# A change to a kernel

A Trainium2 kernel in raw Bass. Each change is traced through the code before it is run; then its result is given, and at the end why.

## The inputs

From the reference program:

~~~python
D_MODEL = 2048
BATCH = 1
SEQ = 256
DEPTH = 2
D_MIX = D_MODEL
HEAD_DIM = 128
N_HEADS_A = 8
N_HEADS_B = 8
D_A = N_HEADS_A * HEAD_DIM
D_B = N_HEADS_B * HEAD_DIM
IDX_HEADS = 16
IDX_DIM = 64
TOPK_MAX = 256
Q_BLOCK = 128
RET_CHUNK = 128
N_BUCKETS = 32
MAX_EXACT = 16
MAX_DISTANCE = 128
ROPE_BASE = 10000.0
EPS = 1e-6
IN_SIZES = (D_A, HEAD_DIM, HEAD_DIM, D_A, IDX_HEADS * IDX_DIM, IDX_DIM, IDX_HEADS, D_B, D_B, D_B, D_B)
N_IN = 2 * D_A + 2 * HEAD_DIM + IDX_HEADS * IDX_DIM + IDX_DIM + IDX_HEADS + 4 * D_B
DEPTH_2 = 1
PLE_DIM = 256
D_CONV = D_MODEL // 2
CONV_K = 3
D_REC = D_MODEL // 2
HG_HEAD_DIM = 128
HG_HEADS = D_REC // HG_HEAD_DIM
HG_VDIM = D_REC // HG_HEADS
CHUNK = 64
LB_FLOOR = 1e-30
IN_SPLITS = [D_CONV, D_CONV, D_CONV, D_CONV,
             D_REC, D_REC, D_REC, D_REC,
             D_MODEL, D_MODEL]
IN_COLS = sum(IN_SPLITS)
_drawn_inputs = setup_inputs
def setup_inputs(seed=0):
    out = dict(first_inputs(seed))
    for name, value in second_inputs(seed + 1).items():
        if name != "x":
            out[name + "_2"] = value
    return out
def setup_inputs(seed=0):
    import zlib
    import numpy as np
    out = dict(_drawn_inputs(seed))
    spreads = {}
    factors = {'q_norm_gain': 8.0,
     'k_norm_gain': 8.0,
     'ret_norm_gain': 4.968,
     'norm_mix_g_2': 4.236,
     'hg_norm_g_2': 64.0,
     'ple_norm_g_2': 64.0,
     'final_norm_g_2': 7.743,
     'p_2': 8.0,
     'w_ple_gate_2': 8.0,
     'w_ple_proj_2': 8.0}
    for name, (base, spread) in spreads.items():
        noise = np.random.default_rng([zlib.crc32(name.encode()), seed]).standard_normal(out[name].shape)
        drawn = base * np.exp(spread * noise) if base else spread * noise
        out[name] = __import__('jax').numpy.asarray(drawn.astype(out[name].dtype))
    for name, factor in factors.items():
        out[name] = (out[name] * factor).astype(out[name].dtype)
    return out
~~~

## The kernel

This version passes the check below. Parts that the changes do not touch are left out, as marked.

~~~python
from contextlib import ExitStack, contextmanager
import math
import numpy as np
import concourse.bass as bass
from concourse import mybir
F32 = mybir.dt.float32
F32R = mybir.dt.float32r
BF16 = mybir.dt.bfloat16
I32 = mybir.dt.int32
U8 = mybir.dt.uint8
ALU = mybir.AluOpType
ACT = mybir.ActivationFunctionType
# ... lines 13 to 94 left out
class Seen:
# ... lines 96 to 102 left out
    def ahead(self, n):
        v = self.next(n)
        self.n -= n
        return v
# ... lines 107 to 117 left out
def build(nc, x, c, positions, rel_bias, norm_gain, w_mod, b_mod, w_in, q_norm_gain, k_norm_gain, ret_norm_gain,
# ... lines 119 to 121 left out
    with ctx:
# ... lines 123 to 284 left out
        qt_ready = sem("qt_ready")
# ... lines 286 to 296 left out
        rqk_turned = sem("rqk_turned")
        rqt_ready = sem("rqt_ready")
        rs_ready = sem("rs_ready")
        rst_ready = sem("rst_ready")
        ret_out = sem("ret_out")
        ret_taken = sem("ret_taken")
        ret_var = sem("ret_var")
        ret_root = sem("ret_root")
        yb_ready = sem("yb_ready")
        act_acc = sem("act_acc")
        lb_stats = sem("lb_stats")
        lb_exp = sem("lb_exp")
        lbc_ready = sem("lbc_ready")
        hg_in = sem("hg_in")
        hg_turned = sem("hg_turned")
        hg_sig = sem("hg_sig")
        hg_f = sem("hg_f")
        hg_ln = sem("hg_ln")
        hg_w = sem("hg_w")
        hg_b = sem("hg_b")
        hg_d1 = sem("hg_d1")
        hg_d2 = sem("hg_d2")
        hg_x1 = sem("hg_x1")
        hg_x2 = sem("hg_x2")
        hg_rstd = sem("hg_rstd")
        hg_a = sem("hg_a")
        hg_at = sem("hg_at")
        hg_axr = sem("hg_axr")
        hg_o = sem("hg_o")
        hg_ss = sem("hg_ss")
        hg_y = sem("hg_y")
        cv_in = sem("cv_in")
        cv_turned = sem("cv_turned")
        cv_u = sem("cv_u")
        cv_pad = sem("cv_pad")
        cv_y = sem("cv_y")
        ya_hi = sem("ya_hi")
        ya_lo = sem("ya_lo")
        p_landed = sem("p_landed")
        fin_g = sem("fin_g")
        fin_ready = sem("fin_ready")
        s_out = sem("s_out")
        x_rows = x[0].rearrange("(m p) d -> p m d", p=P)
        out_rows = out[0].rearrange("(m p) d -> p m d", p=P)
        def ktiles(w):
            return w.rearrange("(k p) n -> p k n", p=P)
        wm = [ktiles(w_mod[l]) for l in range(DEPTH)]
        wi = [ktiles(w_in[l]) for l in range(DEPTH)]
        wo = [ktiles(w_out[l]) for l in range(DEPTH)]
        wi2 = ktiles(w_in_2[0])
        wa2, wb2, wo2 = ktiles(w_a_out_2[0]), ktiles(w_b_out_2[0]), ktiles(w_o_2[0])
        wg2, wp2 = ktiles(w_ple_gate_2[0]), ktiles(w_ple_proj_2[0])
        def full(w):
            return lambda j, col, n: w[:, 4 * j:4 * j + 4, ds(col, n)]
        def two(j, col, n):
            return (wb2 if j < 2 else wa2)[:, 4 * (j % 2):4 * (j % 2) + 4, ds(col, n)]
        REC, GATES = 4096, 8192
        W2_PARTS = [(REC, 2), (REC + 1024, 4), (REC + 3072, 2), (GATES, 8)]
        CG, BG, XA, ZA = 0, 1024, 2048, 3072
        CONV_PAIRS = [(CG, BG), (XA, ZA), (CG + CH, XA + CH), (BG + CH, ZA + CH)]
        def slots_of_chunks():
            plan, item, piece = [{}, {}], 0, 4 * 8
            for l in range(DEPTH):
                for k in range(NCH + 5):
                    rows, mods = [], {}
                    for j in range(4):
                        rows.append(item % RAW)
                        item += 1
                        if 2 * j + 1 in PIECES[l].get(k, ()):
                            mods[2 * j + 1] = piece // 4, piece % 4, item % RAW
                            item, piece = item + 1, piece + 1
                    plan[l][k] = rows, mods
                assert item % RAW == 0 and piece % 4 == 0
            return plan
        PLAN = slots_of_chunks()
        SUM_AT, TAKE_AT = {}, {}
        for l in range(DEPTH):
            for k in range(NCH + 5):
# ... lines 375 to 384 stand in the diff
        block = ctx.enter_context(nc.Block())
        @block.sync
        def _(sp):
            free = Seen(sp, raw_read)
            sp.dma_start(kst[:, :], consts).then_inc(s_const, 16)
            sp.dma_start(vcol[0:96, 0:P], b_mod.rearrange("l (k p) -> (l k) p", p=P)).then_inc(s_vec, 16)
            sp.dma_start(vcol[96:128, 0:P], norm_gain.rearrange("l (k p) -> (l k) p", p=P)).then_inc(s_vec, 16)
            for name, ap in (("c", c), ("norm_mix_g_2", norm_mix_g_2), ("hg_norm_g_2", hg_norm_g_2),
                             ("ple_norm_g_2", ple_norm_g_2), ("lb_param_2", lb_param_2),
                             ("ret_norm_gain", ret_norm_gain), ("q_norm_gain", q_norm_gain),
                             ("k_norm_gain", k_norm_gain)):
                o, k = V2[name]
                sp.dma_start(xn[o:o + k, 0, 0, :], ap.rearrange("l (k p) -> (l k) p", p=P)).then_inc(s_vec, 16)
            o, k = V2["conv_w_2"]
            sp.dma_start(xn[o:o + k, 0, 0, :], conv_w_2[0].rearrange("t (k p) -> (t k) p", p=P)).then_inc(s_vec, 16)
            sp.dma_start(scr[:, 5376:6016], levels.rearrange("p n t -> p (n t)")).then_inc(s_levels, 16)
            def pieces(src, col, n, width=CH, kts=4):
                for j in range(RAW):
                    sp.wait_ge(raw_read, free.next(2))
                    sp.dma_start(raw[:, j, 0:kts, 0:width], src(j, col, width)).then_inc(raw_landed[j], 16)
            with loop(sp, 8, {free: 8}) as i:
                pieces(full(wm[0]), i * CH, CH)
            def land(slot, src, width=CH):
                sp.wait_ge(raw_read, free.next(2))
                sp.dma_start(raw[:, slot, :, 0:width], src).then_inc(raw_landed[slot], 16)
            for l in range(DEPTH):
                for k, g in enumerate(CHUNKS + [NCH] + [0, 1, 2, 3]):
                    rows, mods = PLAN[l][k]
                    w, width = full(wi[l] if k <= NCH else wo[l]), TAIL if g == NCH else CH
                    for j in range(4):
                        land(rows[j], w(j, g * CH, width), width)
                        if 2 * j + 1 in mods:
                            n, q, slot = mods[2 * j + 1]
                            land(slot, full(wm[n // 12])(q, n % 12 * CH, CH))
            for col, n in W2_PARTS:
                with loop(sp, n, {free: 8}) as i:
                    pieces(full(wi2), col + i * CH, CH)
            for pair in CONV_PAIRS:
                for col in pair:
                    pieces(full(wi2), col, CH)
            with loop(sp, 4, {free: 8}) as i:
                pieces(two, i * CH, CH)
            with loop(sp, 4, {free: 8}) as i:
                pieces(full(wo2), i * CH, CH)
            with loop(sp, 4, {free: 8}) as i:
                pieces(full(wg2), i * CH, CH)
            for j in range(RAW):
                sp.wait_ge(raw_read, free.next(2))
                sp.dma_start(raw[:, j, 0:2, :], wp2[:, :, j * CH:(j + 1) * CH]).then_inc(raw_landed[j], 16)
            for m in range(M):
                sp.wait_ge(fin_ready, m + 1)
                sp.dma_start(out_rows[:, m, :], proj[:, m, 0:D]).then_inc(s_out, 16)
            sp.wait_ge(s_out, 16 * M)
        @block.tensor
        def _(pe):
            pe.sem_inc(split_used, SPL)
            pe.sem_inc(turned, 2)
            pe.sem_inc(mod_summed, 2)
            pe.sem_inc(qn_turned, 2)
            pe.sem_inc(hg_turned, 1)
            pe.sem_inc(cv_turned, 2)
            lo = Seen(pe, raw_read, 8)
            taken = Seen(pe, acc_taken)
            t_in, t_lo = Seen(pe, turn_in), Seen(pe, turn_lo)
            def gemm(turns, halves, group, width=CH, side=None, side_per=None, at=None, drain=True,
                     turning=None, turned_x=False, ready=None):
                def turn_pair(p):
                    for k in (2 * p, 2 * p + 1):
                        pe.wait_ge(turn_in, t_in.next())
                        pe.wait_ge(turn_lo, t_lo.next())
                        for m in range(M):
                            tr = pe.transpose(tps[:, k % 2, m * P:(m + 1) * P], xn[:, k % 2, m, :], ident)
                        tr.then_inc(turned, 1)
                assert turns == 1 or not at
                def body(t, first):
                    for x, (slot, kts) in enumerate(halves):
                        buf = x // group % 2
                        if ready and first:
                            ready(x)
                        if turned_x and first and x < 8:
                            t_lo.skip(2)
                            pe.wait_ge(turn_lo, t_lo.ahead(2))
                        if turning is not None and first and x < 8:
                            if x == 0 and turning == 0:
                                turn_pair(0)
                            if x < 7 and 2 * x + 2 >= turning:
                                turn_pair(x + 1)
                            if x == 7:
                                pe.wait_ge(turn_lo, t_lo.ahead(2))
                        if x % group == 0:
                            pe.wait_ge(acc_taken, taken.next())
                        pe.wait_ge(raw_read, lo.next())
                        for u, kt in enumerate(kts):
                            for m in range(M):
                                hi_m, lo_m = (a[:, kt, m * P:(m + 1) * P] for a in (ht_hi, ht_lo))
                                start, stop = x % group == 0 and u == 0, x % group == group - 1 and u == len(kts) - 1
                                o = acc[:, buf, m, 0:width]
                                pe.matmul(o, hi_m, w_hi[:, slot, u, 0:width], start=start, stop=False)
                                pe.matmul(o, hi_m, w_lo[:, slot, u, 0:width], start=False, stop=False)
                                mm = pe.matmul(o, lo_m, w_hi[:, slot, u, 0:width], start=False, stop=stop)
                        mm.then_inc(split_used, 1)
                        if at:
                            l, k = at[0], at[1] + x // 8
                            if x % 8 in PLAN[l][k][1]:
# ... lines 489 to 494 stand in the diff
                if drain:
                    pe.wait_ge(acc_taken, taken.ahead(2))
                per = {taken: len(halves) // group, lo: len(halves)}
                if turns == 1:
                    body(0, True)
                elif side or turning is not None:
                    body(0, True)
                    with loop(pe, turns - 1, {**per, **(side_per or {})}) as i:
                        body(i + 1, False)
                else:
                    with loop(pe, turns, per) as i:
                        body(i, False)
            def chunk_halves(n):
                return [(h % SPL, (2 * h, 2 * h + 1)) for h in range(8)] * n
            early = [0]
            def early_pair(p, source, wait):
                if p == 0:
                    early[0] = t_lo.n
                wait(p)
                for e in range(2):
                    pe.wait_ge(turn_lo, t_lo.ahead(0))
                    for m in range(M):
                        o = e * S + m * P
                        tr = pe.transpose(tps[:, p % 2, o:o + P], source(2 * p + e, m), ident)
                tr.then_inc(turned, 2)
                t_lo.skip(2)
            def early_side(at, source, wait):
                def side(t, x, first):
                    if at < x <= at + 6:
                        early_pair(x - at - 1, source, wait)
                return side
            def late_side(source, wait):
                def side(t, x, first):
                    if x == 3 or x == 4:
                        early_pair(x + 3, source, wait)
                return side
            def early_ready(x):
                if x < 8:
                    pe.wait_ge(turn_lo, early[0] + 2 * x + 4)
            def x_columns(k, m):
                return xres[:, m, k * P:(k + 1) * P]
            def turn(n):
                with loop(pe, n, {t_in: 2, t_lo: 2}):
                    for b in range(2):
                        pe.wait_ge(turn_in, t_in.next())
                        pe.wait_ge(turn_lo, t_lo.next())
                        for m in range(M):
                            tr = pe.transpose(tps[:, b, m * P:(m + 1) * P], xn[:, b, m, :], ident)
                        tr.then_inc(turned, 1)
            pe.wait_ge(s_vec, 16 * 11)
            pe.wait_ge(s_const, 16)
            pe.transpose(tps[:, 0, 0:P], vcol[:, 0:P], ident)
            pe.transpose(tps[:, 0, P:P + NV2], xn[0:NV2, 0, 0, :], ident[0:NV2, 0:NV2]).then_inc(vec_turned, 1)
            m_taken = Seen(pe, mod_taken)
            m_ready = Seen(pe, mod_ready)
            def mod_sums(src, b, parts=1):
                pe.wait_ge(mod_taken, m_taken.next())
                if parts == 1:
                    pe.wait_ge(mod_ready, m_ready.next())
                for j in range(4):
                    for e in range(parts):
                        mm = pe.matmul(tps[:, 1, j:j + 1], src[:, b, e, j * P:(j + 1) * P], ones,
                                       start=e == 0, stop=e == parts - 1)
                mm.then_inc(mod_summed, 1)
            def spread_keys(n):
                if n >= 2:
                    pe.wait_ge(spread_read, n - 1)
                w, g0 = (S, 2 * n) if n < 16 else (P, 4 * (n - 16))
                b_t = bucket_b[:, 0:S] if n < 16 else bucket_b[:, S:S + P]
                for e in range(CH // w):
                    at = P * (g0 + e)
                    mm = pe.matmul(key_cols[:, n % 2, e * w:(e + 1) * w], key_pick[:, at:at + P], b_t,
                                   start=True, stop=True)
                mm.then_inc(keys_spread, 1)
            def look_up(n):
                if n == 16:
                    pe.wait_ge(bias_ready, 1)
                pe.wait_ge(onehot_ready, n + 1)
# ... lines 573 to 606 left out
            qn, qtr, prb, ptr, yr = (Seen(pe, s) for s in (qn_ready, qt_ready, probs_ready, pt_ready, y_ready))
# ... lines 608 to 623 left out
            def index_start(t, x, first):
                if x == 12:
                    pe.wait_ge(acc_taken, taken.ahead(1))
# ... lines 627 to 651 left out
            def heads(t, x, first):
                if first and x == 0:
                    pe.wait_ge(kt_ready, ktt.next())
                    pe.wait_ge(mod_taken, m_taken.ahead(1))
                if x % 8 == 5:
                    pe.wait_ge(mod_taken, m_taken.ahead(1))
                for b in range(2):
# ... lines 659 to 663 left out
                    if x % 8 == 2:
                        pe.wait_ge(qt_ready, qtr.next())
# ... lines 666 to 681 left out
            def retention(l, u):
                p, n = u // 6, u % 6
                if u == 0 or u == 6:
                    pe.wait_ge(mod_taken, m_taken.ahead(1))
                for b in range(2):
# ... lines 687 to 694 left out
                    if n == 2:
                        if p == 0:
                            pe.wait_ge(y_ready, yr.ahead(2))
# ... lines 698 to 710 left out
            for l in range(DEPTH):
                pe.wait_ge(mod_taken, m_taken.ahead(1))
# ... lines 713 to 719 left out
                else:
                    gemm(2, chunk_halves(2), 8, side=heads, side_per={a: 4 for a in (qn, qtr, prb, ptr, yr)}, drain=False)
                gemm(1, chunk_halves(2), 8, at=(l, 12), side=lambda t, x, first: retention(l, x), drain=False)
                gemm(1, chunk_halves(1), 8, at=(l, 14), width=TAIL, side=lambda t, x, first: retention(l, 16 + x), drain=False)
                if l == 0:
                    pe.wait_ge(mod_taken, m_taken.ahead(1))
# ... lines 726 to 793 left out
            def conv_second(t, x, first):
                if x in (2, 3, 5, 6):
                    conv_turn((2, 3, 5, 6).index(x) % 2, gate=False)
                if 10 <= x < 14:
                    if x == 10:
                        pe.wait_ge(hg_y, 1 + NH)
                    for b in range(2):
                        col = 3072 + (2 * (x - 10) + b) * P
                        pe.wait_ge(cv_y, cy.ahead(1 + b))
# ... lines 803 to 806 left out
            def outputs_ready(x):
                if x < 4:
                    pe.wait_ge(turn_lo, t_lo.ahead(2) - 6 + 2 * x)
                else:
                    pe.wait_ge(ya_lo, 2 * x - 6)
            def last_gates(t, x, first):
                if first and (x == 1 or x == 3):
                    pe.wait_ge(turn_lo, t_lo.ahead(2))
# ... lines 815 to 847 left out
            pe.wait_ge(turn_lo, t_lo.ahead(2))
            gemm(1, [(j, (0, 1)) for j in range(4)], 1)
        @block.scalar
        def _(act):
# ... lines 852 to 869 left out
            def split(turns, nh, group, width=CH, halves=2, evac=None, side=None, side_per=None, at=None,
# ... lines 871 to 875 left out
                def body(t, first):
                    for x in range(nh):
                        j = x // halves % RAW
                        if at:
                            rows, mods = PLAN[at[0]][at[1] + x // 8]
                            j = rows[x % 8 // 2]
# ... lines 882 to 887 left out
                        if at and x % 8 in mods:
                            landed[mods[x % 8][2]].skip(16)
# ... lines 890 to 999 left out
            def to_proj(width=CH, func=ACT.Copy, base=0, step=CH, rows=False):
                def evac(g, b):
                    if rows:
# ... lines 1003 to 1006 left out
            for l in range(DEPTH):
# ... lines 1008 to 1057 left out
                def heads(t, x, first):
# ... lines 1059 to 1061 left out
                    if n == 4:
                        for b in range(2):
                            act.wait_ge(qn_turned, qnt.next())
                            act.activation(qt[:, b, :], tps[:, b, 0:S], ACT.Copy, scale=v2("q_norm_gain", l))\
                               .then_inc(qt_ready, 1)
# ... lines 1067 to 1169 left out
            for col, n in W2_PARTS:
                if col >= GATES:
                    evac = to_proj(func=ACT.Sigmoid, base=4096, rows=True)
                else:
                    evac = to_proj(func=ACT.Copy if col == REC + 1024 else ACT.Silu, base=col - REC, rows=True)
# ... lines 1175 to 1186 left out
                if x == 6:
                    act.wait_ge(cv_pad, 1)
                if x in (6, 9, 12, 15):
                    conv_in((x - 6) // 3 % 2)
            def conv_second(t, x, first):
                if x in (6, 7, 9, 10):
                    conv_in((6, 7, 9, 10).index(x) % 2)
                if x >= 14:
                    for k in (2 * x - 28, 2 * x - 27):
                        turn_tile(k, v2("hg_norm_g_2", k), None)
            def outputs(t, x, first):
                if first and x < 2:
                    for k in (2 * x + 4, 2 * x + 5):
                        turn_tile(k, v2("hg_norm_g_2", k), None)
                if first and x in (2, 3, 6, 7):
                    for k in range(2) if x == 2 else range(2, 4) if x == 3 else range(2 * x - 8, 2 * x - 6):
                        act.wait_ge(cv_y, 2 + (NH if k < 4 else NH - 4 + k + 1))
                        act.activation(ht_hi[:, NH + k, :], yp[:, k, :], ACT.Copy).then_inc(ya_hi, 1)
            def conv_evac(pair):
                def evac(g, b):
                    col = pair[g]
                    o = cg2[:, :, col:col + CH] if col < BG else proj[:, :, col - BG:col - BG + CH]
                    scaled_by_row(o, b, ACT.Silu if col >= ZA else ACT.Copy)
                return evac
            for pair, side in zip(CONV_PAIRS, (hgrn_end, None, conv_first, conv_second)):
                evac = conv_evac(pair)
                split(1, 16, 8, evac=evac, side=side, prior=prior, flush=False)
                prior = evac, 1
                ngroups += 2
            split(3, 8, 4, side=outputs, prior=prior)
            split(1, 8, 4, side=lambda t, x, first: early_tiles(x, 0, False))
            def last_inputs(t, x, first):
                early_tiles(x, None, True)
                if x == 10:
                    act.dma_start(proj[:, :, 6144:6400], p_2[0, 0].rearrange("(m p) d -> p m d", p=P))\
                       .then_inc(p_landed, 16)
                    act.dma_start(proj[:, 0, 4096:6144], final_norm_g_2.partition_broadcast(P)).then_inc(fin_g, 16)
            split(1, 16, 8, side=last_inputs)
            split(1, 16, 8, side=lambda t, x, first: early_tiles(x, 8, False, "ple_norm_g_2"))
            def gate_columns(t, x, first):
                early_tiles(x, None, True, "ple_norm_g_2")
                row_steps(x, lambda g: act.wait_ge(acc_taken, ngroups + 8 + g + 1), 3 * DEPTH + 2)
            def embedding_tiles(t, x, first):
                if x == 14:
                    early_pair(0)
            gate_first, gate_last = (to_proj(func=ACT.Sigmoid, base=a, rows=True) for a in (0, 2 * CH))
            split(1, 16, 8, evac=gate_first, side=gate_columns, flush=False)
            split(1, 16, 8, evac=gate_last, side=embedding_tiles, prior=(gate_first, 1), flush=False)
            split(1, 4, 1, halves=1, prior=(gate_last, 1))
            for g in range(4):
                act.wait_ge(x_ready, 2 + 8 + g + 1)
                row_squares(g, D)
            row_root()
        @block.vector
        def _(dve):
            dve.sem_inc(raw_read, 8)
            dve.sem_inc(mod_taken, 1)
            dve.sem_inc(turn_lo, 2)
            dve.sem_inc(dots_used, 2)
            dve.sem_inc(y_ready, 2)
            dve.sem_inc(logits_ready, 2)
            dve.sem_inc(yb_ready, 2)
            dve.sem_inc(hg_y, 1)
            dve.sem_inc(cv_y, 2)
            linked = Seen(dve, dve_link)
            def link(ins):
                ins.then_inc(dve_link, 1)
                dve.wait_ge(dve_link, linked.next())
            hi = Seen(dve, hi_ready)
            results = Seen(dve, split_used, SPL)
            t_hi, t_lo = Seen(dve, turn_hi), Seen(dve, turn_lo)
            def split(turns, nh, group, width=CH, halves=2, evac=None, side=None, side_per=None, at=None,
                      turning=None, scales=None, prior=None, flush=True):
                gb = nh // group
                def take(g, b):
                    dve.wait_ge(split_used, results.next(group))
                    evac(g, b)
                def body(t, first):
# ... lines 1265 to 1272 stand in the diff
                                          raw[:, j, 2 * (x % halves):2 * (x % halves) + 2, 0:width],
                                          w_hi[:, x % SPL, :, 0:width].bitcast(F32), ALU.subtract).then_inc(raw_read, 1)
                        own.skip(1)
                        if turning is not None and first and turning <= 2 * x < 16:
                            for k in (2 * x, 2 * x + 1):
# ... lines 1278 to 1285 stand in the diff
                        if evac and x % group == min(3, group - 1) and not (first and x < group):
                            g = x // group - 1
                            take(t * gb + g, g % 2)
                        if first and prior and x == 3:
                            last, n, size = prior
                            dve.wait_ge(split_used, results.next(size))
                            last(n, n % 2)
                        if side:
                            side(t, x, first)
                body(0, True)
                if turns > 1:
                    per = {hi: nh, results: nh if evac else 0, **(side_per or {})}
                    if evac in owners:
                        per.update(owners[evac])
                    per.update({s: 16 * nh // (RAW * halves) for s in m_land})
                    per[own] = nh
                    with loop(dve, turns - 1, per) as i:
                        body(i + 1, False)
                if not evac:
                    results.skip(turns * nh)
                elif flush:
                    take(turns * gb - 1, (turns * gb - 1) % 2)
            owners = {}
            def turn_tile(k, scale, bias, in_place=False):
                dve.wait_ge(turn_hi, t_hi.next())
                b, h, o = k % 2, ht_hi[:, k, :].bitcast(F32), ht_lo[:, k, :]
                if bias is not None:
                    dve.wait_ge(turn_lo, t_lo.next())
                    src = xt(k) if in_place else tps[:, b, 0:S]
                    link(dve.tensor_scalar(ttmp2[:, b, :], src, scale, bias, ALU.mult, ALU.add))
                    r = dve.tensor_tensor(o, ttmp2[:, b, :], h, ALU.subtract)
                elif scale is not None:
                    r = dve.scalar_tensor_tensor(o, tps[:, b, 0:S], scale, h, ALU.mult, ALU.subtract)
                else:
                    r = dve.tensor_tensor(o, tps[:, b, 0:S], h, ALU.subtract)
                if bias is None:
                    t_lo.skip(1)
                r.then_inc(turn_lo, 1)
            def early_pair(p, gain=None):
                dve.wait_ge(turn_hi, t_hi.next(2))
                for e in range(2):
                    k = 2 * p + e
                    src, h, o = tps[:, p % 2, e * S:(e + 1) * S], ht_hi[:, k, :].bitcast(F32), ht_lo[:, k, :]
                    if gain:
                        r = dve.scalar_tensor_tensor(o, src, v2(gain, k), h, ALU.mult, ALU.subtract)
                    else:
                        r = dve.tensor_tensor(o, src, h, ALU.subtract)
                    t_lo.skip(1)
                    r.then_inc(turn_lo, 1)
            def early_tiles(x, begin, end, gain=None):
                if begin is not None and 5 <= x - begin < 8:
                    early_pair(x - begin - 5, gain)
                if end and x < 3:
                    early_pair(x + 3, gain)
                if end and (x == 7 or x == 8):
                    early_pair(x - 1, gain)
            dve.memset(rb_diag, 0.0).then_inc(rb_zeroed, 1)
            dve.wait_ge(s_pos, 48)
            dve.tensor_copy(prow, prow_i)
            link(dve.tensor_copy(pcol, pcol_i))
            for m in range(M):
                o, q = (slice(0, S), slice(0, S)) if m == 0 else (slice(S, 384), slice(P, S))
                r = dve.tensor_scalar(rel[:, o], prow[:, q], pcol[:, m:m + 1], None, ALU.subtract)
            link(r)
            r = dve.tensor_scalar(bucket, rel, 0.0, float(EXACT), ALU.max, ALU.min)
            for j in range(1, NB - EXACT):
                link(r)
                thr = math.ceil(EXACT * (MAXD / EXACT) ** (j / (NB - EXACT)))
                r = dve.scalar_tensor_tensor(bucket_b if j == NB - EXACT - 1 else bucket, rel, float(thr), bucket,
                                             ALU.is_ge, ALU.add)
            r.then_inc(buckets_ready, 1)
            dve.wait_ge(s_levels, 16)
            dve.tensor_copy(lvm[:, :, :], scr[:, 5376:6016].rearrange("p (n t) -> p n t", t=P))
            dve.wait_ge(vec_ready, 1)
            lp = v2("lb_param_2", 0, NH)
            dve.tensor_tensor(lb_t[:, 0, :], lp, lp, ALU.subtract).then_inc(lb_stats, 1)
            m_free, m_sum = Seen(dve, mod_summed), Seen(dve, mod_summed, 2)
            m_land = [Seen(dve, s) for s in raw_landed]
            own = Seen(dve, raw_read, 8)
            def mod_piece(to, b, q, slot, one_sum=False):
# ... lines 1366 to 1368 left out
                for u in range(2):
                    if q or u:
                        dve.wait_ge(raw_read, own.ahead(0))
# ... lines 1372 to 1380 left out
                if q == 3 and one_sum:
                    dve.wait_ge(raw_read, own.ahead(0))
                    dve.tensor_tensor(to[:, b, 0, :], to[:, b, 0, :], to[:, b, 1, :], ALU.add).then_inc(mod_ready, 1)
            def mod_take(cm):
                dve.wait_ge(mod_summed, m_sum.next())
                dve.tensor_tensor(modc[:, ds(cm * 4, 4)], tps[:, 1, 0:4], vcol[:, ds(V1["b_mod"][0] + cm * 4, 4)],
                                  ALU.add).then_inc(mod_taken, 1)
# ... lines 1388 to 1428 left out
            def mod_turn(i, first=False):
                for b in range(2):
                    for q in range(4):
                        mod_piece(macc, b, q, q)
                        if q == 1 and not (first and b == 0):
                            mod_take(2 * i + b - 1)
# ... lines 1435 to 1440 left out
            mod_take(7)
# ... lines 1442 to 1446 left out
            for l in range(DEPTH):
# ... lines 1448 to 1483 left out
                def norms_and_selection(t, x, first):
                    if x == 0 or x == 2:
                        index_sum(6 + x // 2)
                    if x == 2:
                        dve.wait_ge(dots_used, du.ahead(1))
# ... lines 1489 to 1498 left out
                        link(r)
                        for m in range(M):
                            r = dve.match_replace(tiles[m], tmp8[:, m, :], tiles[m], -3.4e38)
                        link(r)
                    if x == 4 + TOPK // 8:
                        dve.tensor_scalar(mb, idx, -3.2e38, -1e30, ALU.is_ge, ALU.mult).then_inc(sel_ready, 1)
                    if x == 13:
                        dve.wait_ge(acc_taken, accs.next())
                        squares(0, 4)
                    if x == 14:
                        scales(0, 4)
                def outputs(col):
                    for b in range(2):
                        dve.wait_ge(probs_ready, prb.next())
                        link(dve.reciprocal(st[:, 52 + 2 * b:54 + 2 * b], st[:, 48 + 2 * b:50 + 2 * b]))
                        dve.wait_ge(heads_out, ho.next())
                        for m in range(M):
                            g = proj[:, m, ds(col + b * HD, HD)]
                            r = dve.scalar_tensor_tensor(g, sps[:, b, m * P:(m + 1) * P], st[:, 52 + 2 * b + m:53 + 2 * b + m],
                                                         g, ALU.mult, ALU.mult)
                        r.then_inc(y_ready, 1)
                def heads(t, x, first):
                    if x % 8 == 3 and not (first and x < 8):
                        outputs(t * (-4 * HD) + (GA + (4 if x > 8 else 10) * HD))
                    if x % 8 == 6:
                        for b in range(2):
                            dve.wait_ge(scores_ready, sc.next())
                            dve.wait_ge(lb_ready, lbr.next())
                            link(dve.scalar_tensor_tensor(lg[:, b, :], sps[:, b, 0:384], SCALE, lb_s[:, b, :],
                                                          ALU.mult, ALU.add))
                            dve.tensor_reduce(st[:, 44 + 2 * b:45 + 2 * b], lg[:, b, 0:P], AX, ALU.max, negate=True)\
                               .then_inc(logits_ready, 1)
                            dve.tensor_reduce(st[:, 45 + 2 * b:46 + 2 * b], lg[:, b, P:384], AX, ALU.max, negate=True)\
                               .then_inc(max_ready, 1)
                def retention(u):
                    if u % 6 == 0 and u >= 6:
                        for b in range(2):
                            dve.wait_ge(rs_ready, rsr.next())
                            k = C_KG + 2 * (u // 6 - 1) + b
                            dve.scalar_tensor_tensor(rst[:, b, 0:S], sps[:, b, 0:S], kst[:, k:k + 1], maskt,
                                                     ALU.mult, ALU.mult)
                            dve.scalar_tensor_tensor(rst[:, b, S:S + P], sps[:, b, S:S + P], kst[:, k + NH:k + NH + 1],
                                                     maskt[:, 0:P], ALU.mult, ALU.mult).then_inc(rst_ready, 1)
                    if u % 6 == 2 and u >= 8:
                        for b in range(2):
                            dve.wait_ge(ret_taken, rtk.next())
                            for m in range(M):
                                r = dve.bn_stats(bns[:, 2 * b + m, :], ro[:, b, m, :])
                        link(r)
                        dve.sem_inc(dve_passed, 1)
                        for n in range(4):
                            r = dve.bn_aggr(mv[:, n, :], bns[:, n, :])
                        r.then_inc(ret_var, 1)
                    if u % 6 == 4 and u >= 10:
                        dve.wait_ge(ret_root, rrt.next())
                        link(dve.reciprocal(st[:, 4:8], st[:, 0:4]))
                        for n in range(4):
                            col = VB + (2 * (u // 6 - 1) + n // 2) * HD
                            r = dve.tensor_scalar(proj[:, n % 2, col:col + HD], ro[:, n // 2, n % 2, :], mv[:, n, 0:1],
                                                  st[:, 4 + n:5 + n], ALU.subtract, ALU.mult)
                        r.then_inc(yb_ready, 2)
                split(1, 16, 8, at=(l, 0), turning=0, scales=of_layer(l))
                if l == 0:
                    dve.wait_ge(s_const, 16)
                    angles()
                    lower_bound()
                split(1, 16, 8, at=(l, 2))
                link(dve.memset(idx, 0.0))
                split(1, 16, 8, at=(l, 4), side=index)
                split(1, 16, 8, at=(l, 6), side=norms_and_selection)
                dve.wait_ge(ga_ready, gar.next())
                if l == 0:
                    split(1, 16, 8, at=(l, 8), side=heads)
                    split(1, 16, 8, at=(l, 10), side=lambda t, x, first: heads(1, x, False))
                else:
                    split(2, 16, 8, side=heads, side_per={sc: 4, lbr: 4, prb: 4, ho: 4, linked: 8})
                def last_outputs(t, x, first):
                    if x == 0:
                        outputs(GA + 2 * HD)
# ... lines 1578 to 1585 stand in the diff
                def gated(g, b):
                    dve.wait_ge(gate_bc, 16 * (l + 1))
                    dve.wait_ge(x_ready, xfree.next())
                    dve.tensor_tensor(proj[:, 1, b * 1024:(b + 1) * 1024].rearrange("p (m n) -> p m n", m=M),
                                      acc[:, b, :, :],
                                      proj[:, 0, ds(g * CH, CH)].unsqueeze(1).broadcast_to([P, M, CH]),
                                      ALU.mult).then_inc(acc_taken, 1)
                owners[gated] = {xfree: 2}
                def last_pair(t, x, first):
                    if first and x == 0:
                        retention(26)
                    if first and x == 1:
                        retention(28)
                if l == 0:
                    split(1, 16, 8, evac=gated, at=(l, 15), side=last_pair, turning=0, scales=of_outputs(l), flush=False)
                    split(1, 16, 8, evac=lambda g, b: gated(g + 2, b), at=(l, 17), prior=(gated, 1, 8))
                    mod_take(TAKES[l, 19, 3])
                else:
                    split(1, 16, 8, evac=gated, side=last_pair, turning=0, scales=of_outputs(l), flush=False)
                    split(1, 16, 8, evac=lambda g, b: gated(g + 2, b), prior=(gated, 1, 8), flush=False,
                          side=lambda t, x, first: early_tiles(x, 8, False, "norm_mix_g_2"))
                accs.skip(4)
            prior = (gated, 3, 8)
            def first_columns(t, x, first):
                early_tiles(x, None, True, "norm_mix_g_2")
                row_steps(x)
            hsg, hln, hwr, har, hrt = (Seen(dve, s) for s in (hg_sig, hg_ln, hg_w, hg_a, hg_rstd))
            bsc = hb.rearrange("p (m t) -> p m t", m=M)
            lfs = hs[:, 0:S].rearrange("p (m t) -> p m t", m=M)
            def hgrn_merge():
                dve.wait_ge(hg_a, har.next())
                for r in range(5):
                    dve.sem_inc(dve_passed, 1)
                    src = (sps[:, r // 2, r % 2 * S:(r % 2 + 1) * S] if r < 4 else tps[:, 1, 0:S])\
                        .rearrange("p (m t) -> p m t", m=M)
                    o = dve.copy_predicated(hat, lvm[:, r, :].unsqueeze(1).broadcast_to([P, M, P]), src)
                    if r < 4:
                        link(o)
                o.then_inc(hg_at, 1)
            def hgrn_y(g):
                dve.wait_ge(hg_rstd, hrt.next())
                for m in range(M):
                    og = proj[:, m, ds(3072 + g * HD, HD)]
                    r = dve.scalar_tensor_tensor(og, tps[:, 1, S + m * P:S + (m + 1) * P], st[:, 4 + m:5 + m], og,
                                                 ALU.mult, ALU.mult)
                r.then_inc(hg_y, 1)
            def hgrn_products(w, part):
                wk, hq = wks[w], hqs[w]
                if part == 0:
                    dve.wait_ge(hg_w, hwr.next())
                for _, first_half, second, mid in level_views(wk, hq, range(4) if part == 0 else range(4, LEVELS)):
                    dve.tensor_tensor(second[0], second[0], second[1], ALU.mult)
                if part:
                    dve.tensor_tensor(wk[:, LEVELS, P:S], wk[:, LEVELS, P:S], hq[:, P:S], ALU.mult).then_inc(hg_x2, 1)
            def hgrn(t, x, first):
                g, n, c = 2 * t + x // 8, x % 8, x // 8
                begin = first and x < 8
                wk = wks[c]
                if n == 0 and not first:
                    hgrn_merge()
                if (n == 1 or n == 2) and not begin:
                    hgrn_products(1 - c, n - 1)
                if n == 4 and not first:
                    hgrn_y(g - 2)
                if n == 5:
                    dve.wait_ge(hg_sig, hsg.next())
                    one_lb, floor = lbc[:, ds(g, 1)], lbc[:, ds(NH + g, 1)]
                    dve.tensor_scalar(hks[c], hks[c], one_lb, None, ALU.mult)
                    link(dve.tensor_scalar(hb, hs[:, 0:S], one_lb, floor, ALU.mult, ALU.add))
                    dve.tensor_scalar(hs[:, 0:S], hb, 2.0 ** -60, None, ALU.max)
                    dve.tensor_scalar(hs[:, S:2 * S], hb, 2.0 ** -60, 2.0 ** 60, ALU.min, ALU.mult).then_inc(hg_f, 1)
                if n == 6:
                    dve.wait_ge(hg_ln, hln.next())
                    link(dve.tensor_tensor(hs[:, 0:S], hs[:, 0:S], hs[:, S:2 * S], ALU.add))
                    for m in range(M):
                        r = dve.tensor_tensor_scan(bsc[:, m, :], ones128, lfs[:, m, :], 0.0, ALU.mult, ALU.add)
                    r.then_inc(hg_b, 1)
                    dve.wait_ge(hg_b, hbd.next())
                    for _, first_half, second, mid in level_views(wk, hb, range(4)):
# ... lines 1665 to 1777 left out
        def _(pool):
# ... lines 1779 to 1807 left out
            for l in range(DEPTH):
# ... lines 1809 to 1812 left out
                pool.wait_ge(turned, xfree.ahead(2))
# ... lines 1814 to 1841 left out
                pool.wait_ge(qn_turned, qnf.ahead(2))
# ... lines 1843 to 1946 left out
~~~

## The check

Each version is built for the chip and then run in the instruction-level simulator with its race detector on. The run must end, and the outputs must be finite and agree with the reference within bounds. A version can fail by a data race, a semaphore race, a deadlock, NaN or inf, wrong values, a read of memory that it has not written, or a refusal by the build. The simulator fills memory that was never written with NaN and refuses most reads of bytes that still belong to an earlier tile.

## Change 1, to the kernel above

~~~diff
--- before.py
+++ after.py
@@ -375,10 +375,12 @@
                 for x, (n, q, slot) in PLAN[l][k][1].items():
                     if q == 3:
                         SUM_AT[n], TAKE_AT[n] = (l, k, 7), (l, k + 1, 3)
-                        if 8 <= k < 12:
-                            SUM_AT[n], TAKE_AT[n] = (l, k + 1, 3), (l, k + 1, 4)
+                        if 8 <= k < 11:
+                            SUM_AT[n], TAKE_AT[n] = (l, k + 1, 1), (l, k + 1, 5)
+                        if k == 11:
+                            SUM_AT[n], TAKE_AT[n] = (l, 12, 3), (l, 12, 7)
                         if k == 13:
-                            SUM_AT[n], TAKE_AT[n] = (l, 14, 5), (l, 14, 8)
+                            SUM_AT[n], TAKE_AT[n] = (l, 14, 5), (l, 15, 1)
         SUMS, TAKES = ({v: n for n, v in d.items()} for d in (SUM_AT, TAKE_AT))
         def home(n):
             return macc_h if 8 + 5 <= n < 8 + 8 else macc
@@ -489,6 +491,8 @@
                                 lo.skip(2)
                             if (l, k, x % 8) in SUMS:
                                 n = SUMS[l, k, x % 8]
+                                if 8 <= k < 12:
+                                    pe.wait_ge(qt_ready, qtr.ahead(2))
                                 mod_sums(home(n), n % 2)
                         if side:
                             side(t, x, first)
@@ -1265,8 +1269,8 @@
                     for x in range(nh):
                         j = x // halves % RAW
                         if at:
-                            l, k = at[0], at[1] + x // 8
-                            rows, mods = PLAN[l][k]
+                            here = at[0], at[1] + x // 8, x % 8
+                            rows, mods = PLAN[here[0]][here[1]]
                             j = rows[x % 8 // 2]
                         dve.wait_ge(hi_ready, hi.next())
                         dve.tensor_tensor(w_lo[:, x % SPL, :, 0:width],
@@ -1278,8 +1282,8 @@
                                 turn_tile(k, *(scales(k) if scales else (None, None)))
                         if x % halves == 0:
                             m_land[j].skip(16)
-                        if at and (l, k, x % 8) in TAKES:
-                            mod_take(TAKES[l, k, x % 8])
+                        if at and here in TAKES:
+                            mod_take(TAKES[here])
                         if at and x % 8 in mods:
                             n, q, slot = mods[x % 8]
                             mod_piece(home(n), n % 2, q, slot, one_sum=True)
@@ -1578,8 +1582,6 @@
                     retention(x)
                 split(1, 16, 8, at=(l, 12), side=last_outputs)
                 split(1, 8, 8, at=(l, 14), width=TAIL, side=lambda t, x, first: retention(16 + x))
-                if l == 0:
-                    mod_take(TAKES[l, 14, 8])
                 retention(24)
                 accs.skip(8)
                 gar.skip(1)
~~~

### Trace

1. The hunks.
   - Hunk 1: `SUM_AT`/`TAKE_AT`. For k = 8..10 the sum moves from (k+1, 3) to (k+1, 1) and the take from (k+1, 4) to (k+1, 5). For k = 11 the sum stays at (12, 3) and the take moves from (12, 4) to (12, 7). For k = 13 the sum stays at (14, 5) and the take moves from the pseudo-slot (14, 8) to (15, 1).
   - Hunk 2: in PE `gemm`, a wait on `qt_ready` before `mod_sums` when 8 <= k < 12 (bank of `tps[:, 1]`).
   - Hunks 3 and 4: in DVE `split`, the tuple `here` replaces `l, k`.
   - Hunk 5: the explicit `mod_take(TAKES[l, 14, 8])` after the tail chunk is removed (semaphore `mod_taken`).

2. Counts of `mod_taken` and `mod_summed`. DVE opens with `dve.sem_inc(mod_taken, 1)`. `mod_sums` does `pe.wait_ge(mod_taken, m_taken.next())`, so sum number N needs N, that is N-1 takes plus the opening one. After it, `m_taken.ahead(1)` is N+1, which means the take of that very sum. `mod_summed` opens at 2, and `m_sum = Seen(dve, mod_summed, 2)` makes take N wait for sum N. Every `m_taken.ahead(1)` on PE is therefore a wait for the DVE take of the latest sum.

3. Sums for k = 8..10, for example the sum at (10, 1). Does it overwrite q transposes still in `tps[:, 1]`? The scalar engine reads `tps[:, b, 0:S]` into `qt` and increments `qt_ready` once per b. PE consumes two per chunk under `if x % 8 == 2`. At (10, 1) four have been consumed, so `qtr.ahead(2)` is 6, which covers chunk 10's two copies. The sum then writes columns 0..3 of a bank already read. `qtr` is assigned in the PE function before the calls that pass `at`, so the name resolves.

4. Does that wait form a cycle with the scalar engine? The copy sits at `n == 4`. The definition of `n` and the PE lines that issue the q transposes are left out. The printed `if first and x == 0:` wait on `mod_taken` suggests the transposes come at x = 0. The last gemm uses slots 0..3 against DVE's `x % SPL`, so SPL is at least 4. With n = x % 8, the scalar engine at x = 4 needs PE's half 0 at most, and `mm.then_inc(split_used, 1)` comes before the new wait. No cycle shows in the printed lines; the left-out ones cannot settle it fully.

5. Take at (k+1, 5). PE at `x % 8 == 5` waits for `mod_taken` in its side. DVE at x = 5 takes after its subtract and before its x = 6 wait on `scores_ready`. The take needs the sum from PE's x = 1. DVE's x = 3 `outputs` precedes the take, as it preceded the old take at x = 4. This closes, since nothing printed in DVE up to x = 5 needs PE's x = 5 of the same chunk.

6. Sum at (12, 3), take at (12, 7). PE's `retention` at u = 6 waits for this take. DVE at x = 6 first runs `retention(6)`, waiting on `rs_ready` for pair u // 6 - 1 = 0, which PE's p = 0 steps (u = 0..5) supply. DVE's x = 7 needs the scalar engine's half 7, whose slot is free after PE's half 3. Would the scalar engine stop at or before u = 6 on PE's u = 6 transposes? Its retention lines are left out, so this link stays open and carries no weight.

7. Hunks 3 and 4. `here` is bound only under `if at:` and read only after `at and`. The later `n, q, slot = mods[x % 8]` does not use `l` or `k`. `TAKES[here]` has the same keys as before. This closes.

8. Sum at (14, 5), take at (15, 1). That such a sum exists for l = 0 follows from the removed `mod_take(TAKES[l, 14, 8])`, which would have been a missing key otherwise.
   - PE after the tail: `gemm(1, chunk_halves(1), 8, at=(l, 14), ...)`, then `if l == 0: pe.wait_ge(mod_taken, m_taken.ahead(1))`. No hunk touches this wait. By step 2 it asks for the take of the sum at (14, 5).
   - Previously DVE ran that take right after its split for chunk 14, before `retention(24)`, so PE was released there.
   - Now DVE goes on: `retention(24)`, then `split(1, 16, 8, evac=gated, at=(l, 15), side=last_pair, turning=0, ...)`. The take is reached only at x = 1.

9. Can DVE reach x = 1 while PE stands at that wait? At x = 0 the body runs the subtract, then `turning <= 2 * x < 16` holds as 0 <= 0, so `turn_tile(0)` and `turn_tile(1)` run. Each begins with `dve.wait_ge(turn_hi, t_hi.next())`. `turn_hi` follows the scalar engine's high part, taken from `tps` after PE's transposes. In the printed `gemm` those are issued by `if x == 0 and turning == 0: turn_pair(0)`, inside the output gemm, which comes after the blocked PE wait. The call itself is among the lines left out, but it can only follow line 725, since chunk 14's gemm has no `turning`.

10. Could those tiles be supplied earlier, so that x = 0 passes `turn_tile`? Even then `side` at x = 0 is `last_pair`, which calls `retention(26)`. Since 26 % 6 == 2, it runs `dve.wait_ge(ret_taken, rtk.next())` for pair 3. Pair 3's `rst` operand is produced by DVE only in `retention(24)`, issued after DVE's whole split for chunk 14. PE's tail side covers u = 16..23. PE work on pair 3 that needs `rst_ready` from `retention(24)` could sit inside the tail only if PE waited there. Whether this is a second obstacle in the same place rests on left-out lines.

11. Could `retention(24)` itself stall first? It waits on `rs_ready` for pair 3, which PE's p = 3 steps (u = 18..23) give inside the tail. It passes, so DVE does arrive at chunk 15.

12. The cycle: PE waits on `mod_taken`, DVE's `mod_take` at (15, 1). DVE stands at x = 0 on `turn_hi`. The scalar engine waits on `turned` from PE transposes. Those stand in PE's stream behind the `mod_taken` wait. DVE works its waits in program order, so the take cannot overtake `turn_tile`. No other printed take increments `mod_taken` meanwhile.

13. Weighing. The moves at chunks 10 to 12 are guarded by `qt_ready` and by the `mod_taken` waits at x = 5 and u = 6, apart from a few left-out lines. The move of the last take into chunk 15 leaves PE's wait after the tail in front of the transposes that DVE needs before the take. That cycle does not depend on timing and arises in layer 0. The forecast is a deadlock, with PE at the wait after chunk 14 and DVE in the first half of chunk 15.

Verdict before the run: it deadlocks (chance of passing: 4 in 100).

### Result

The version deadlocked.

~~~text
DeadlockException: Deadlock detected!
simulate(): machine quiescent with 23 timeline(s) still parked — deadlock:
  core 0 I-10587: parked on SemWait { wait: SyncWait { sync_type: semaphore, id: 148, ant_name: Some("turned"), wait_mode: sem_ge_imm, wait_value: Some(3), wait_reg: None }, receive_overhead_ns: 8 }
  core 0 I-13635: parked on SemWait { wait: SyncWait { sync_type: semaphore, id: 149, ant_name: Some("turn_hi"), wait_mode: sem_ge_imm, wait_value: Some(17), wait_reg: None }, receive_overhead_ns: 7 }
[cut]
~~~

## Trying a fix

Steps 9 and 12 found this: `turn_hi` 17 is DVE's `turn_tile(0)` at (15, 0), after sixteen input tiles. `turned` 3 is the opening 2 plus one transpose, likely awaited by the scalar engine. The take must precede chunk 15; (14, 7) keeps it inside the split.

~~~diff
--- before.py
+++ after.py
@@ -381,5 +381,5 @@
                             SUM_AT[n], TAKE_AT[n] = (l, 12, 3), (l, 12, 7)
                         if k == 13:
-                            SUM_AT[n], TAKE_AT[n] = (l, 14, 5), (l, 15, 1)
+                            SUM_AT[n], TAKE_AT[n] = (l, 14, 5), (l, 14, 7)
         SUMS, TAKES = ({v: n for n, v in d.items()} for d in (SUM_AT, TAKE_AT))
         def home(n):
~~~

At (14, 7) DVE needs only PE's sum at (14, 5), and the take then releases PE's wait after the tail. Against the original place, the take moves only ahead of a possible `mod_piece` at x = 7 and of `retention(23)`, which does nothing. One take per sum remains. The deadlock shows DVE got through chunks 8 to 12, but a later fault or wrong values there could still surface. Chance of passing: 88 in 100.

The patched version passed the check.

The run confirms that a take inside the tail releases PE; the patched version was not run on a chip. The patch cures the fault and gives up the take's place in chunk 15. The forecast's "DVE needs only PE's sum at (14, 5)" is true of the take alone: DVE's half 7 also waits on `hi_ready`. That the scalar engine awaits `turned` 3 guesses at left-out lines. No run tested the `qt_ready` hunk alone.

## Why change 1 failed

The rule comes from the code: a take may not sit behind a wait that PE work after the `mod_taken` wait alone can meet. Before the change, the explicit `mod_take(TAKES[l, 14, 8])` after the tail split kept the take in front of the tiles. A chip would hang too: the Trainium skill's page on debugging hangs names unsatisfiable semaphore waits as a cause (not run).

The trace in hindsight. The forecast was right, and steps 8, 9 and 12 decided it. Step 7 is false where it says that `TAKES[here]` has the same keys as before: in a split with `turning`, the loop `for k in (2 * x, 2 * x + 1)` overwrites `k` for x below 8, so the old lookup at (15, 1) would have used (0, 3, 1), and `here` changes that. The forecast does not rest on that sentence. Steps 4, 6, 9 and 10 rested partly on left-out lines. The patched version keeps the moves at chunks 10 to 12 and passes, which settles steps 4 and 6 in the simulator. Step 10's wait, `retention(26)` on `ret_taken`, stands in the patched version as well; there the take comes first, so PE is not held by that `mod_taken` wait.

To carry over. When a consumer step is moved later in one engine's stream, list every wait that now stands in front of it, and check whether the engine waiting for that step must pass its own wait before it can satisfy them.
